# A change to a kernel

A Trainium2 kernel in raw Bass. Each change is traced through the code before it is run; then its result is given, and at the end why.

## The inputs

From the reference program:

~~~python
D_MODEL = 2048
BATCH = 1
SEQ = 512
DEPTH = 2
D_MIX = D_MODEL
BR = D_MIX // 4
CONV_A_WIDTH = 3
ATT_HEADS = 8
ATT_HEAD_DIM = BR // ATT_HEADS
DILATIONS = ((128, 1), (512, 4), (2048, 16))
BLK = 128
REL_BUCKETS = 32
REL_MAX_DIST = 2048
LRU_HEADS = 8
LRU_HEAD_DIM = BR // LRU_HEADS
CONV_C_WIDTH = 4
LRU_C = 8.0
S5_CH = 16
S5_GROUPS = BR // S5_CH
S5_STATE = 64
N_IN = 4 * BR + 4 * BR + 2 * BR + 2 * BR
ALPHA = (2 * DEPTH) ** 0.25
BETA = (8 * DEPTH) ** -0.25
LN_EPS = 1e-5
kernel_name = "hybrid_parallel_conv_dilattn_rglru_s5"
~~~

The reference program's inputs, by name, type and shape:

~~~text
x: float32 [1, 512, 2048]
c: float32 [1, 2048]
rel_bias: float32 [32, 8]
w_ada: float32 [2, 2048, 6144]
b_ada: float32 [2, 6144]
w_in: float32 [2, 2048, 6144]
conv_a: float32 [2, 3, 512]
conv_c: float32 [2, 4, 512]
conv_c_b: float32 [2, 512]
lru_wa: float32 [2, 8, 64, 64]
lru_ba: float32 [2, 512]
lru_wx: float32 [2, 8, 64, 64]
lru_bx: float32 [2, 512]
lru_lambda: float32 [2, 512]
s5_lam_re: float32 [2, 32, 64]
s5_lam_im: float32 [2, 32, 64]
s5_log_dt: float32 [2, 32]
s5_b_re: float32 [2, 32, 64, 16]
s5_b_im: float32 [2, 32, 64, 16]
s5_c_re: float32 [2, 32, 16, 64]
s5_c_im: float32 [2, 32, 16, 64]
s5_d: float32 [2, 512]
s5_w_glu: float32 [2, 512, 512]
s5_b_glu: float32 [2, 512]
w_out: float32 [2, 2048, 2048]
ln_g: float32 [2, 2048]
ln_b: float32 [2, 2048]
~~~

## The kernel

This version passes the check below. Parts that the changes do not touch are left out, as marked.

~~~python
import math
from contextlib import ExitStack
import numpy as np
import concourse.bass as bass
from concourse import mybir
F32 = mybir.dt.float32
F32R = mybir.dt.float32r
I32 = mybir.dt.int32
ALU = mybir.AluOpType
ACT = mybir.ActivationFunctionType
AX_X = mybir.AxisListType.X
P = 128
D = 2048
S = 512
DEPTH = 2
BR = D // 4
KT = D // P
CT = BR // P
ST = S // P
N_IN = 12 * BR
HEADS = 8
HD = BR // HEADS
# ... lines 23 to 26 left out
ALPHA = (2 * DEPTH) ** 0.25
# ... lines 28 to 31 left out
LRU_C = 8.0
GELU_C = math.sqrt(2 / math.pi)
UNITS = ("d_u", "c_x", "q", "k", "v", "c_g", "d_g", "a_c", "a_x", "b_g", "a_g", "a_b")
COLUMN = dict(a_b=0, a_c=1, a_x=2, a_g=3, q=4, k=5, v=6, b_g=7, c_x=8, c_g=9, d_u=10, d_g=11)
# ... lines 36 to 42 stand in the diff
OUT_K = (4, 5, 2, 3, 0, 1, 6, 7)
AHEAD_OF_GLU = 6
EARLY_K = [2 * kk + j for kk in OUT_K[:AHEAD_OF_GLU] for j in range(2)]
OP_PLACE = {2 * kk + j: 2 * i + j for i, kk in enumerate(OUT_K) for j in range(2)}
ADA_RING = 4
PRO_RING = 7
# ... lines 49 to 65 left out
    def __init__(self, sem, per=0, first=0):
        self.sem, self.per, self.first, self.local = sem, per, first, 0
    def at(self, n, step=0):
        return step * self.per + (self.first + n)
class Line:
    def __init__(self, eng):
        self.eng, self.step, self.last = eng, 0, None
    def __call__(self, ins, sig, n=1):
        ins.then_inc(sig.sem, n)
        sig.local += n
        self.last = sig
        return ins
    def settle(self):
        self.eng.wait_ge(self.last.sem, self.last.at(self.last.local, self.step))
    def enter(self, step, *sigs):
        self.step = step
        for s in sigs:
            s.local = 0
def trunk(nc, A, out):
# ... lines 85 to 87 left out
    with ExitStack() as ctx:
        def sb(name, shape, dt=F32):
            return ctx.enter_context(nc.sbuf_tensor(name, shape, dt))
        def signal(name, per=0, first=0):
            return Signal(ctx.enter_context(nc.semaphore(name)), per, first)
        op_hi = sb("op_hi", [P, KT, S], F32R)
        op_lo = sb("op_lo", [P, KT, S], F32R)
        y_t = sb("y_t", [P, KT, S])
        z = y_t[:, :, :].rearrange("p (s n) t -> p s (n t)", s=ST)
        raw = sb("raw", [P, NRAW, KH * P])
        w_hi = sb("w_hi", [P, NHL, KH * P], F32R)
        w_lo = sb("w_lo", [P, NHL, KH * P], F32R)
# ... lines 100 to 116 left out
        ident = sb("ident", [P, P])
# ... lines 118 to 129 left out
        hs = sb("hs", [P, 2, KT])
# ... lines 131 to 158 left out
        out_hi = [w_hi[:, 0, :], w_hi[:, 1, :], w_hi_x[:, 0, :], w_hi_x[:, 1, :]]
        out_lo = [w_lo[:, 0, :], w_lo[:, 1, :], w_lo_x[:, 0, :], w_lo_x[:, 1, :]]
# ... lines 161 to 165 left out
        hf = work[:, 16:18, :]
# ... lines 167 to 182 left out
        bank = [ctx.enter_context(nc.psum_tensor(f"bank{i}", [P, S], F32)) for i in range(8)]
# ... lines 184 to 198 left out
        pro_in = [signal(f"pro_in{i}") for i in range(PRO_RING)]
        pro_used = signal("pro_used")
# ... lines 201 to 203 left out
        layers = []
        for l in range(DEPTH):
            s, n = Layer(), f"_{l}"
            s.raw_in = [signal(f"raw_in{i}" + n, HALF // NRAW * 16) for i in range(NRAW)]
            s.hi_done = signal("hi_done" + n, HALF)
            s.hi_used = signal("hi_used" + n, HALF, NHL)
            s.neg_done = signal("neg_done" + n, HALF)
            s.lo_in = [signal(f"lo_in{i}" + n, HALF // NHL * 16) for i in range(NHL)]
            s.raw_used = signal("raw_used" + n, HALF, NRAW)
            s.mm_done = signal("mm_done" + n, HALF, NHL)
# ... lines 214 to 219 left out
            s.scale_sum = signal("scale_sum" + n) if l < DEPTH - 1 else None
# ... lines 221 to 235 left out
            s.ada = KT * len(ADA_CHUNKS[l])
            s.ada_in = [signal(f"ada_in{i}" + n, s.ada // ADA_RING * 16) for i in range(ADA_RING)]
            s.ada_used = signal("ada_used" + n, s.ada, ADA_RING)
            s.from_one = [s.c_done, s.p_copy, s.pv_done, s.step_end, *s.gate_used, *s.free]
# ... lines 240 to 245 stand in the diff
            s.glu_mm = signal("glu_mm" + n)
            s.glu_t = signal("glu_t" + n)
            s.diag = signal("diag" + n)
# ... lines 249 to 251 left out
            s.ln_in = signal("ln_in" + n) if l == DEPTH - 1 else None
# ... lines 253 to 257 left out
            s.xn = signal("xn" + n)
            layers.append(s)
        w_in_v = A["w_in"].rearrange("l (k p) n -> l p k n", p=P)
# ... lines 261 to 268 left out
        def unit_copied(eng, s, name, ct):
            u = UNITS.index(name)
# ... lines 271 to 273 left out
        def _(sp):
# ... lines 275 to 288 left out
            for l in range(DEPTH):
                parameters(l)
            for a in range(4 * KT):
                chunk, k = a // KT, a % KT
# ... lines 293 to 302 left out
                if a >= PRO_RING:
                    sp.wait_ge(pro_used.sem, a - PRO_RING + 1)
                sp.dma_start(pro_ring[(a - 1) % PRO_RING],
                             w_ada_v[0, k, :, 0:4 * BR * 2].rearrange("p (i n) -> p i n", i=2)
# ... lines 307 to 317 stand in the diff
                    for i, name in enumerate(("s5_b_re", "s5_b_im")):
                        src = A[name][l].rearrange("(s g) p c -> (g p) s c", g=2)
                        sp.dma_start(s5_raw[:, i, :].rearrange("p (s c) -> p s c", s=SQ),
                                     src[:, step * SQ:(step + 1) * SQ, :]).then_inc(s.s5_in.sem, 16)
# ... lines 322 to 333 left out
                def bias_loads(step):
                    if step:
                        sp.wait_ge(s.to_act.sem, s.to_act.at(2, step - 1))
                    elif l:
                        sp.wait_ge(layers[l - 1].mm_done.sem, layers[l - 1].mm_done.at(W_OUT, CT))
                    for h in range(2):
                        sp.dma_start(bias_t[:, h, :], bias_d[step * 2 + h]).then_inc(s.mix_in.sem, 16)
                def ada_load(a, step, src):
                    sp.wait_ge(s.ada_used.sem, s.ada_used.at(a + 1 - ADA_RING, step))
                    sp.dma_start(ada_in[:, a % ADA_RING, :], src).then_inc(s.ada_in[a % ADA_RING].sem, 16)
# ... lines 344 to 354 stand in the diff
                                sp.wait_ge(pro_used.sem, 4 * KT)
                            s5_loads(0)
                            lru_loads(0)
                            bias_loads(0)
                        if step < CT - 1:
# ... lines 360 to 363 left out
                        for place in range(ADA_PLACES):
                            if max(3 * place // 2 + 1, 1 + place, 2 - step) == n:
                                for a in range(place * per_place, (place + 1) * per_place):
                                    of, part = ADA_CHUNKS[l][a // KT]
                                    ada_load(a, step, w_ada_v[of, a % KT, :, step * S + part * P:(step + 1) * S + part * P])
                    if step < CT - 1:
                        s5_loads(step + 1)
                def scale_pair(pair):
                    for a in (2 * pair, 2 * pair + 1):
                        at = 16 * P + S * (a // KT)
                        ada_load(a, CT, w_ada_v[l + 1, a % KT, :, at:at + S])
                for n in range(W_OUT):
                    chunk, kk = n // 8, OUT_K[n % 8]
                    sp.wait_ge(s.raw_used.sem, s.raw_used.at(n + 1 - NRAW, CT))
                    sp.dma_start(raw[:, n % NRAW, :].rearrange("p (k n) -> p k n", k=2),
                                 w_out_v[l, :, 2 * kk:2 * kk + 2, chunk * S:(chunk + 1) * S])\
                        .then_inc(s.raw_in[n % NRAW].sem, 16)
                    for pair in range(CT * KT // 2 if l < DEPTH - 1 else 0):
                        if n == (pair if pair < 2 else PAIRS_AT[pair - 2] + NRAW):
                            scale_pair(pair)
                    if n == NRAW - 1:
                        sp.wait_ge(s.step_end.sem, s.step_end.at(0, CT))
                        sp.dma_start(w_glu, A["s5_w_glu"][l].rearrange("(k p) n -> p k n", p=P))\
                            .then_inc(s.glu_in.sem, 16)
                    if n == 10:
                        sp.wait_ge(s.op_hi.sem, 2 * KT)
                        sp.wait_ge(s.op_lo.sem, 2 * KT)
# ... lines 391 to 394 left out
                    for i, name in ((0, "ln_g"), (1, "ln_b")):
                        if l and n == 11 + i:
                            sp.wait_ge(s.gb_mm.sem, 4)
                            sp.dma_start(ln_prev[:, i, :], A[name][l - 1].partition_broadcast(P))\
                                .then_inc(s.z_in.sem, 16)
                        if l == DEPTH - 1 and n == 10 + ST + i:
# ... lines 401 to 406 stand in the diff
                else:
                    for t in range(ST):
                        sp.wait_ge(s.xn.sem, t + 1)
# ... lines 410 to 412 left out
        def _(pool):
            for sig in (*layers[0].from_one, *layers[1].from_one):
                pool.sem_inc(sig.sem, 1)
            pool.memset(ident[:, :], 0.0).then_inc(const_done.sem, 1)
# ... lines 417 to 419 left out
            pool.affine_select(out=ident[:, :], in_=ident[:, :], compare_op=ALU.not_equal, fill=1.0, base=0,
# ... lines 421 to 439 left out
            last = S - 1
            near = last - P
# ... lines 442 to 448 left out
            while d < S:
# ... lines 450 to 453 left out
                row_op(pool.tensor_copy(brow[:, 0, last - e:last - d + 1],
# ... lines 455 to 457 left out
            for l, s in enumerate(layers):
                pool.sem_inc(s.raw_used.sem, NRAW)
                def split_lo(n, step, ahead=0):
# ... lines 461 to 468 stand in the diff
                    pool.wait_ge(s.hf_done.sem, k + 1)
                    pool.tensor_tensor(op_lo[:, k, :], hf[:, k % 2, :], op_hi[:, k, :].bitcast(F32),
                                       ALU.subtract).then_inc(s.op_lo.sem, 1)
                for step in range(CT):
                    for n in range(2, HALF):
                        split_lo(n, step)
                    split_lo(0, step, 1)
                    split_lo(1, step, 1)
        @block.scalar
        def _(act):
            act.wait_ge(setup_dve.sem, 1)
            act.activation(cond[:, :], ada_b[:, 0, 48:64], ACT.Tanh, scale=0.5).then_inc(setup_act.sem, 1)
# ... lines 481 to 484 left out
            act.activation(tmp[:, 0, :, :], tmp[:, 0, :, :], ACT.Tanh, scale=0.5).then_inc(setup_act.sem, 1)
            act.activation(tmp[:, 5, :, :], tmp[:, 1, :, :], ACT.Sin, scale=TWO_PI).then_inc(setup_act.sem, 1)
            act.activation(tmp[:, 6, :, :], tmp[:, 1, :, :], ACT.Sin, scale=TWO_PI / 2).then_inc(setup_act.sem, 1)
            act.wait_ge(setup_dve.sem, 4)
            act.activation(tmp[:, 3, :, 0:4], tmp[:, 3, :, 0:4], ACT.Ln).then_inc(setup_act.sem, 1)
            act.wait_ge(setup_act.sem, 7)
            act.activation(tmp[:, 4, :, 0:4], tmp[:, 3, :, 0:4], ACT.Tanh, scale=0.5).then_inc(setup_act.sem, 1)
# ... lines 492 to 497 stand in the diff
                    act.wait_ge(slot.sem, slot.at(16 * (n // NRAW + 1), step) + ahead * slot.per)
                    act.wait_ge(s.hi_used.sem, s.hi_used.at(n + 1 - NHL, step) + ahead * HALF)
                    act.activation(w_hi[:, n % NHL, :], raw[:, n % NRAW, :], ACT.Copy).then_inc(s.hi_done.sem, 1)
                    act.wait_ge(s.mm_done.sem, s.mm_done.at(n + 1 - NHL, step) + ahead * HALF)
# ... lines 502 to 517 stand in the diff
                    def unit(name):
                        u = UNITS.index(name)
                        act.wait_ge(s.mm_done.sem, s.mm_done.at(2 * u + 2, ct))
                        return bank[u % 2][:, :], s.free[u % 2]
                    def copy(name, dst, scale=1.0):
                        ps, free = unit(name)
                        act.activation(dst, ps, ACT.Copy, scale=scale).then_inc(free.sem, 1)
                    def gate(name, i, use):
                        ps, free = unit(name)
                        act.wait_ge(s.gate_used[i].sem, s.gate_used[i].at(use, ct))
                        act.activation(gt[:, i, :], ps, ACT.Tanh, scale=0.5)
                        act.activation(gx[:, i, :], ps, ACT.Copy).then_inc(free.sem, 1)
                    def exps(h):
                        act.wait_ge(s.to_act.sem, s.to_act.at(2, ct))
                        for t in range(ST):
                            i = ST * h + t
                            e = act.activation(prob_of[h][t], prob_of[h][t], ACT.Exp, bias=soft[:, 1, i:i + 1],
                                               scale=1.0, accum_out=soft[:, 2, i:i + 1])
                        e.then_inc(s.from_act.sem, 1)
                    def p_copy(g):
# ... lines 538 to 542 left out
                        for h in range(2):
                            act.wait_ge(s.full[5 + h].sem, s.full[5 + h].at(1 + ST + g + 1, ct))
                            act.activation(p_t[h][g % 2][:, 0:n], bank[5 + h][:, 0:n], ACT.Copy).then_inc(s.p_copy.sem, 1)
                    def lru():
                        act.wait_ge(s.full[5].sem, s.full[5].at(1, ct))
                        act.wait_ge(s.full[6].sem, s.full[6].at(1, ct))
                        act.activation(lru_s[0], bank[5][:, :], ACT.Tanh, scale=0.5,
                                       bias=lru_c[:, l, bass.ds(ct + 4, 1)]).then_inc(s.free[5].sem, 1)
                        act.activation(lru_s[1], bank[6][:, :], ACT.Tanh, scale=0.5,
                                       bias=lru_c[:, l, bass.ds(ct + 8, 1)]).then_inc(s.free[6].sem, 1)
                        act.wait_ge(s.free[5].sem, s.free[5].at(1, ct))
                        act.activation(lru_s[0], lru_s[0], ACT.Tanh, scale=lru_c[:, l, bass.ds(ct, 1)],
# ... lines 555 to 557 left out
                    def rotation():
                        act.wait_ge(s.to_act.sem, s.to_act.at(1, ct))
                        act.activation(rot[:, 0, :, :], rot[:, 0, :, :], ACT.Sin, scale=TWO_PI)
                        act.activation(rot[:, 1, :, :], rot[:, 1, :, :], ACT.Sin, scale=-TWO_PI,
# ... lines 562 to 565 left out
                    for n in range(2, HALF):
# ... lines 567 to 589 left out
                        if n == 14:
                            act.wait_ge(s.full[7].sem, s.full[7].at(s.full[7].per, ct))
                            act.wait_ge(s.pv_done.sem, s.pv_done.at(0, ct))
                            act.activation(work[:, 10, :], bank[7][:, :], ACT.Copy).then_inc(s.free[7].sem, 1)
# ... lines 594 to 612 left out
                    act.activation(gel, gel, ACT.Tanh, scale=GELU_C).then_inc(s.from_act.sem, 1)
                def split_out(n):
                    slot = s.raw_in[n % NRAW]
                    act.wait_ge(slot.sem, slot.at(16 * (n // NRAW + 1), CT))
                    if slot_of(n) < NHL:
                        act.wait_ge(s.hi_used.sem, s.hi_used.at(before(n), CT))
                        act.wait_ge(s.raw_used.sem, s.raw_used.at(before(n), CT))
                    act.activation(out_hi[slot_of(n)], raw[:, n % NRAW, :], ACT.Copy).then_inc(s.hi_done.sem, 1)
                def late_op_hi(m):
                    act.wait_ge(s.d_done.sem, m + 1)
                    act.activation(op_hi[:, 12 + m, :], glu_t[:, m, :], ACT.Copy).then_inc(s.op_hi.sem, 1)
                act.wait_ge(s.mm_done.sem, s.mm_done.at(0, CT))
                for k in EARLY_K:
                    if k == 8:
                        act.wait_ge(s.gate_used[0].sem, s.gate_used[0].at(1, CT - 1))
                    if k == 4:
                        act.wait_ge(s.gate_used[0].sem, s.gate_used[0].at(2, CT - 1))
                    if k == 0:
                        act.wait_ge(s.gate_used[1].sem, s.gate_used[1].at(2, CT - 1))
                    act.activation(op_hi[:, k, :], y_t[:, k, :], ACT.Copy).then_inc(s.op_hi.sem, 1)
                for n in range(2, AHEAD_OF_GLU + NHL):
                    split_out(n)
                for m in range(4):
                    act.wait_ge(s.glu_mm.sem, m + 1)
                    act.activation(glu_t[:, m, :], bank[4 + m][:, :], ACT.Tanh, scale=0.5,
# ... lines 638 to 640 left out
                for c in range(4):
                    act.wait_ge(s.gb_mm.sem, c + 1)
                    act.activation(gate_b[:, c, :], bank[4 + c][:, :], ACT.Copy).then_inc(s.gb.sem, 1)
                    if c == 0:
                        late_op_hi(3)
# ... lines 646 to 651 stand in the diff
        @block.tensor
        def _(pe):
            def turn(out_, in_, sig):
                n = in_.shape[0]
                return pe.transpose(out_, in_, ident[0:n, 0:n]).then_inc(sig.sem, 1)
            pe.wait_ge(const_done.sem, 14)
            pe.wait_ge(row_dma.sem, 16 * 15 * DEPTH)
            for l in range(DEPTH):
# ... lines 660 to 663 left out
            for l in range(DEPTH):
# ... lines 665 to 671 left out
            def channels(s, ks):
                for k in ks:
                    if k >= 4:
                        pe.wait_ge(s.hf_done.sem, k - 3)
                    for t in range(ST):
                        mm = pe.transpose(bank[3 + k % 4][:, P * t:P * (t + 1)], z[:, t, P * k:P * (k + 1)], ident[:, :])
                    mm.then_inc(s.h_bank.sem, 1)
            pe.wait_ge(x_io.sem, 16)
            for chunk in range(4):
                channels(layers[0], range(4 * chunk, 4 * chunk + 4))
                pe.wait_ge(pro_used.sem, KT * (chunk + 1))
                for j in range(8):
                    mm = pe.matmul(bank[7][:, j:j + 1], pro_acc[chunk % 2][:, j // 4, P * (j % 4):P * (j % 4 + 1)],
# ... lines 685 to 699 stand in the diff
                        mm.then_inc(s.full[b].sem, 1)
                    def s5_turn():
                        pe.wait_ge(s.bb_done.sem, s.bb_done.at(1, ct))
                        is_free(4, 0)
                        for i in range(2):
                            pe.transpose(bank[4][:, P * i:P * (i + 1)],
                                         s5_bb[:, i, :, :, :].rearrange("p a b c -> p (a b c)"), ident[:, :])
                        for i in range(2):
                            mm = pe.transpose(bank[4][:, P * (2 + i):P * (3 + i)],
                                              s5_cc[:, i, :, :].rearrange("p a b -> p (a b)"), ident[:, :])
# ... lines 710 to 735 left out
                    def scores(t):
# ... lines 737 to 742 left out
                        for w in (slice(0, n // 2), slice(n // 2, n)):
                            for h in range(2):
                                heads = slice(64 * h, 64 * h + 64)
# ... lines 746 to 749 left out
                    def p_turn(g):
                        for h in range(2):
# ... lines 752 to 755 left out
                            for kb in TURNS[g]:
                                for t in range(kb, ST):
                                    at = TURN_AT[kb] + P * (t - kb)
                                    mm = pe.transpose(bank[5 + h][:, at:at + P], prob_of[h][t][:, P * kb:P * (kb + 1)],
                                                      ident[:, :])
                            fill(5 + h, mm)
                    def weigh(g):
# ... lines 763 to 765 left out
                        for kb in TURNS[g]:
                            n = P * (ST - kb)
                            for w in (slice(0, n // 2), slice(n // 2, n)) if kb % 2 else (slice(0, n),):
# ... lines 769 to 775 left out
                    def v_turn():
                        unit_copied(pe, s, "v", ct)
                        is_free(7, 0)
                        for t in range(ST):
                            mm = pe.transpose(bank[7][:, P * t:P * (t + 1)], v_t[:, P * t:P * (t + 1)], ident[:, :])
# ... lines 781 to 790 left out
                    between = [[] for _ in range(HALF)]
# ... lines 792 to 798 left out
                    for t, at in enumerate((9, 10, 12, 13)):
                        put(at, scores, t)
                    put(11, v_turn)
                    for g, (at_turn, at_weigh) in enumerate(((16, 18), (18, 20), (20, 22))):
# ... lines 803 to 809 stand in the diff
                        pe.wait_ge(s.hi_done.sem, s.hi_done.at(n + 1, ct))
                        o = bank[u % 2][:, :]
                        for j in range(KH):
                            k, w = half * KH + j, slice(P * j, P * (j + 1))
                            if u == 0:
                                pe.wait_ge(s.op_lo.sem, k + 1)
                            pe.matmul(o, w_hi[:, n % NHL, w], op_hi[:, k, :], start=k == 0, stop=False)
                            mm = pe.matmul(o, w_hi[:, n % NHL, w], op_lo[:, k, :], start=False, stop=False)
                        mm.then_inc(s.hi_used.sem, 1)
                        lo_ready(n, ct)
                        for j in range(KH):
                            k, w = half * KH + j, slice(P * j, P * (j + 1))
                            mm = pe.matmul(o, w_lo[:, n % NHL, w], op_hi[:, k, :], start=False, stop=k == KT - 1)
                            if j == 0:
                                mm.then_inc(s.raw_used.sem, 1)
# ... lines 825 to 830 stand in the diff
                    pe.wait_ge(s.glu_in.sem, 16)
                    pe.wait_ge(s.step_end.sem, s.step_end.at(0, CT))
                    for m in range(4):
                        for k in range(4):
# ... lines 835 to 837 left out
                def gate_rows():
                    for c in range(4):
                        pe.wait_ge(s.diag.sem, c + 1)
                        pe.wait_ge(s.glu_t.sem, c + 1)
                        pe.matmul(bank[4 + c][:, :], ones[:, :], diag[c], start=True, stop=True)\
# ... lines 843 to 848 stand in the diff
                            ready = s.op_lo if x is op_lo else s.op_hi
                            pe.wait_ge(ready.sem, KT + OP_PLACE[k] + 1)
# ... lines 851 to 857 stand in the diff
                        lo_ready(n, CT)
                    else:
                        pe.wait_ge(s.raw_used.sem, s.raw_used.at(n + 1, CT))
                for n in range(BY_TOKENS):
# ... lines 862 to 867 left out
                    pe.wait_ge(s.hi_done.sem, s.hi_done.at(n + 1, CT))
                    if n < NHL:
                        for t in range(ST):
                            out_mm(n, t, op_hi, out_hi)
                        w_lo_ready(n)
                        for t in range(ST):
                            mm = out_mm(n, t, op_hi, out_lo)
                        mm.then_inc(s.mm_done.sem, 1)
                        for t in range(ST):
                            mm = out_mm(n, t, op_lo, out_hi)
                        mm.then_inc(s.hi_used.sem, 1)
                        continue
                    for t in range(ST):
                        if c >= 2 and i == 0:
                            pe.wait_ge(s.y_used.sem, 4 * (c - 2) + t + 1)
                        out_mm(n, t, op_hi, out_hi)
                        mm = out_mm(n, t, op_lo, out_hi)
                    mm.then_inc(s.hi_used.sem, 1)
                    w_lo_ready(n)
                    for t in range(ST):
                        mm = out_mm(n, t, op_hi, out_lo)
                        if i == 7 and t < ST - 1:
                            mm.then_inc(s.y_mm.sem, 1)
                    mm.then_inc(s.mm_done.sem, 1)
                for t in range(ST):
                    for n in range(BY_TOKENS, W_OUT):
# ... lines 894 to 904 stand in the diff
                if l < DEPTH - 1:
                    pe.wait_ge(s.ada_used.sem, s.ada_used.at(4 * KT, CT))
                    pe.wait_ge(s.y_used.sem, 12)
# ... lines 908 to 912 left out
        def branch_loop(dve, l, s, line, own, tt, ts, stt, repeat):
            ADD, SUB, MUL = ALU.add, ALU.subtract, ALU.mult
            pr = {name: at for name, (at, _) in ROWS.items()}
            with dve.Fori(0, CT) as ct:
# ... lines 917 to 922 left out
                def ada(*counts):
                    for _ in range(counts[l] if counts else 0):
                        a = pieces[0]
                        pieces[0] += 1
                        chunk, k = a // KT, a % KT
# ... lines 928 to 932 left out
                        else:
                            ts(acc, src, cond[:, 0:1], MUL).then_inc(s.ada_used.sem, 1)
# ... lines 935 to 1103 left out
                dve.sem_inc(s.gate_used[0].sem, 1)
                s.gate_used[0].local += 1
                own(silu2(1, "a_g", gx[:, 1, :]), s.own)
                dve.wait_ge(s.mm_done.sem, s.mm_done.at(HALF, ct))
# ... lines 1108 to 1120 left out
        def _(dve):
# ... lines 1122 to 1125 left out
            def tt(o, a, b, op):
                return dve.tensor_tensor(o, a, b, op)
            def ts(o, a, s1, op0, s2=None, op1=None):
                if op1 is None:
                    return dve.tensor_scalar(o, a, s1, None, op0)
                return dve.tensor_scalar(o, a, s1, s2, op0, op1)
# ... lines 1132 to 1135 left out
            ADD, SUB, MUL = ALU.add, ALU.subtract, ALU.mult
# ... lines 1137 to 1139 left out
            for s in layers:
                dve.sem_inc(s.ada_used.sem, ADA_RING)
            sched = Signal(param_own.sem, 0, 0)
            own(dve.tensor_copy(j_row[:, :], j_int[:, :]), sched)
            dve.wait_ge(row_dma.sem, 16 * 15 * DEPTH)
# ... lines 1145 to 1160 left out
            def preparation():
# ... lines 1162 to 1199 left out
                own(ts(tmp[:, 4, :, 4:8], tmp[:, 4, :, 0:4], -1.0, MUL, 1.0, ADD), sched)
                own(dve.reciprocal(tmp[:, 4, :, 4:8], tmp[:, 4, :, 4:8]), sched)
                own(stt(tmp[:, 4, :, 0:4], tmp[:, 4, :, 0:4], 2.0, tmp[:, 4, :, 4:8], MUL, MUL), sched)
                own(tt(tmp[:, 4, :, 4:8], tmp[:, 2, :, 0:4], tmp[:, 4, :, 0:4], SUB), sched)
                own(ts(tmp[:, 4, :, 0:4], tmp[:, 4, :, 0:4], 1.0, ADD), sched)
# ... lines 1205 to 1208 left out
                own(ts(lru_c[:, :, 0:4], tmp[:, 3, :, 0:4], LRU_C / 4, MUL), sched)
                r = ROWS["lru_ba"][0]
                own(ts(lru_c[:, :, 4:12], par[:, :, r:r + 8], 0.5, MUL), sched)
                r = ROWS["s5_b_glu"][0]
                own(ts(glu_hb[:, :, :], par[:, :, r:r + 4], 0.5, MUL), sched)
            parameters()
            def conditioned(chunk):
                dve.wait_ge(pro_sum.sem, chunk + 1)
                w, sums = slice(4 * chunk, 4 * chunk + 4), bank[7]
                own(tt(hs[:, 1, w], sums[:, 0:4], ada_b[:, 0, w], ADD), sched)
                line(stt(hs[:, 0, w], sums[:, 4:8], 1.0, ada_b[:, 0, 16 + 4 * chunk:20 + 4 * chunk], ADD, ADD), first_hs)
            first_hs = Signal(layers[0].hs.sem, 0, 0)
            for chunk in range(4):
                acc = pro_acc[chunk % 2]
                for k in range(KT):
                    a = KT * chunk + k
# ... lines 1225 to 1228 left out
                    dve.wait_ge(pro_in[(a - 1) % PRO_RING].sem, 16 * (a // PRO_RING + 1))
                    if k:
                        dve.wait_ge(pro_used.sem, a)
                        op = stt(acc, pro_ring[(a - 1) % PRO_RING], cond[:, k:k + 1], acc, MUL, ADD)
                    else:
                        op = ts(acc, pro_ring[(a - 1) % PRO_RING], cond[:, 0:1], MUL)
                    op.then_inc(pro_used.sem, 1)
            conditioned(3)
            for l, s in enumerate(layers):
                if l:
                    pre = Signal(s.pre.sem, 0, 0)
                    g, b = ROWS["ln_g"][0], ROWS["ln_b"][0]
                    dve.wait_ge(layers[l - 1].scale_sum.sem, 1)
                    own(tt(ada_t[:, l, 16:32], bank[0][:, 0:16], ada_b[:, l, 16:32], ADD), pre)
                    own(ts(hs[:, 0, :], ada_t[:, l, 16:32], 1.0, ADD), pre)
# ... lines 1244 to 1249 stand in the diff
                post = Signal(s.post.sem, 0, 0)
                def split_lo(n):
                    dve.wait_ge(s.hi_done.sem, s.hi_done.at(n + 1, CT))
                    if slot_of(n) < NHL:
                        dve.wait_ge(s.mm_done.sem, s.mm_done.at(before(n), CT))
                    tt(out_lo[slot_of(n)], raw[:, n % NRAW, :], out_hi[slot_of(n)].bitcast(F32), SUB)\
                        .then_inc(s.raw_used.sem, 1)
                def scale_pair(pair):
                    for a in (2 * pair, 2 * pair + 1):
                        c, k, ring = a // KT, a % KT, s.ada_in[a % ADA_RING]
                        src = ada_in[:, a % ADA_RING, :]
                        dve.wait_ge(ring.sem, ring.at(16 * (a // ADA_RING + 1), CT))
                        if k:
                            dve.wait_ge(s.ada_used.sem, s.ada_used.at(a, CT))
                            stt(scale_acc[c], src, cond[:, k:k + 1], scale_acc[c], MUL, ADD).then_inc(s.ada_used.sem, 1)
                        else:
                            ts(scale_acc[c], src, cond[:, 0:1], MUL).then_inc(s.ada_used.sem, 1)
                def normed(c, t):
                    w = slice(S * c, S * (c + 1))
                    own(tt(z[:, t, w], z[:, t, w], ln_prev[:, 0, w], MUL), post)
                    own(tt(z[:, t, w], z[:, t, w], ln_prev[:, 1, w], ADD), post)
                def evict(c, t):
                    w = slice(S * c, S * (c + 1))
                    if t < ST - 1:
                        dve.wait_ge(s.y_mm.sem, 3 * c + t + 1)
                    else:
                        dve.wait_ge(s.mm_done.sem, s.mm_done.at(8 * (c + 1), CT))
# ... lines 1277 to 1282 left out
                def split_op(k):
                    dve.wait_ge(s.op_hi.sem, KT + OP_PLACE[k] + 1)
                    y = glu_t[:, k - 12, :] if k >= 12 else y_t[:, k, :]
                    tt(op_lo[:, k, :], y, op_hi[:, k, :].bitcast(F32), SUB).then_inc(s.op_lo.sem, 1)
                def gate_diag(c):
                    tt(diag[c].rearrange("p (a b) -> p a b", a=4),
                       ident[:, :].unsqueeze(1).to_broadcast([P, 4, P]),
# ... lines 1290 to 1296 left out
                for i in range(NHL):
                    dve.wait_ge(s.lo_in[i].sem, s.lo_in[i].at(16, CT))
                    dve.sem_inc(s.raw_used.sem, 1)
# ... lines 1300 to 1338 left out
                for t in range(ST):
# ... lines 1340 to 1347 left out
                    norm.then_inc(s.xn.sem, 1)
                dve.wait_ge(s.xn.sem, ST)
# ... lines 1350 to 1364 left out
~~~

## The check

Each version is built for the chip and then run in the instruction-level simulator with its race detector on. The run must end, and the outputs must be finite and agree with the reference within bounds. A version can fail by a data race, a semaphore race, a deadlock, NaN or inf, wrong values, a read of memory that it has not written, or a refusal by the build. The simulator fills memory that was never written with NaN and refuses most reads of bytes that still belong to an earlier tile.

## Change 1, to the kernel above

~~~diff
--- before.py
+++ after.py
@@ -36,7 +36,7 @@
 HALF = 2 * len(UNITS)
 KH = KT // 2
 NRAW, NHL = 3, 2
-FIRST_SPLIT = (12, 12)
+FIRST_SPLIT = 12
 W_OUT = 32
 BY_TOKENS = 28
 PAIRS_AT = [n for n in range(2, 26) for _ in range(2 if 9 <= n <= 12 or 21 <= n <= 24 else 1)]
@@ -240,6 +240,7 @@
             s.h_bank = signal("h_bank" + n)
             s.hs = signal("hs" + n)
             s.hf_done = signal("hf_done" + n)
+            s.hf_odd = signal("hf_odd" + n) if l else None
             s.op_hi = signal("op_hi_done" + n)
             s.op_lo = signal("op_lo_done" + n)
             s.glu_in = signal("glu_in" + n)
@@ -307,11 +308,14 @@
                              [:, :, chunk * S:(chunk + 1) * S]).then_inc(pro_in[(a - 1) % PRO_RING].sem, 16)
             sp.wait_ge(bias_done.sem, HEADS)
             sp.dma_start(bias_d.rearrange("h p t -> p h t"), work[:, 8:16, :]).then_inc(bias_io.sem, 16)
+            def raw_load(l, step, n):
+                s, at = layers[l], step * P + COLUMN[UNITS[n // 2]] * BR
+                sp.wait_ge(s.raw_used.sem, s.raw_used.at(n + 1 - NRAW, step))
+                sp.dma_start(raw[:, n % NRAW, :].rearrange("p (k n) -> p k n", k=KH),
+                             w_in_v[l, :, (n % 2) * KH:(n % 2 + 1) * KH, at:at + P])\
+                    .then_inc(s.raw_in[n % NRAW].sem, 16)
+            sp.wait_ge(pro_used.sem, 4 * KT - PRO_RING + NRAW)
             for l, s in enumerate(layers):
-                if l == 0:
-                    sp.wait_ge(pro_used.sem, 4 * KT - PRO_RING + NRAW)
-                else:
-                    sp.wait_ge(layers[l - 1].raw_used.sem, layers[l - 1].raw_used.at(W_OUT, CT))
                 def s5_loads(step):
                     if step:
                         sp.wait_ge(s.c_done.sem, s.c_done.at(SQ, step - 1))
@@ -344,11 +348,8 @@
                 per_place = len(ADA_CHUNKS[l])
                 for step in range(CT):
                     for n in range(HALF):
-                        at = step * P + COLUMN[UNITS[n // 2]] * BR
-                        sp.wait_ge(s.raw_used.sem, s.raw_used.at(n + 1 - NRAW, step))
-                        sp.dma_start(raw[:, n % NRAW, :].rearrange("p (k n) -> p k n", k=KH),
-                                     w_in_v[l, :, (n % 2) * KH:(n % 2 + 1) * KH, at:at + P])\
-                            .then_inc(s.raw_in[n % NRAW].sem, 16)
+                        if l == 0 or step or n >= NRAW:
+                            raw_load(l, step, n)
                         if step == 0 and n == NRAW - 1:
                             if l == 0:
                                 sp.wait_ge(bias_io.sem, 16 * 10)
@@ -401,6 +402,9 @@
                             sp.dma_start(ln_last[i], A[name][l].partition_broadcast(P))\
                                 .then_inc(s.ln_in.sem, 16)
                 if l < DEPTH - 1:
+                    sp.wait_ge(s.raw_used.sem, s.raw_used.at(W_OUT, CT))
+                    for n in range(NRAW):
+                        raw_load(l + 1, 0, n)
                     for t in range(ST):
                         sp.wait_ge(s.xn.sem, t + 1)
                         sp.dma_start(xn_v[:, t, :], z[:, t, :]).then_inc(x_io.sem, 16)
@@ -461,8 +465,11 @@
                     pool.wait_ge(s.neg_done.sem, s.neg_done.at(n + 1, step) + ahead * HALF)
                     pool.dma_start(w_lo[:, n % NHL, :], raw[:, n % NRAW, :], accum_op=ALU.add)\
                         .then_inc(s.lo_in[n % NHL].sem, 16)
-                for k in range(KT):
-                    if k == FIRST_SPLIT[l]:
+                if l:
+                    split_lo(0, 0)
+                    split_lo(1, 0)
+                for k in range(0 if l else KT):
+                    if k == FIRST_SPLIT:
                         split_lo(0, 0)
                         split_lo(1, 0)
                     pool.wait_ge(s.op_hi.sem, k + 1)
@@ -492,6 +499,14 @@
             for h in range(HEADS):
                 act.wait_ge(bias_mm.sem, h + 1)
                 act.activation(work[:, 8 + h, :], bank[3 + h % 4][:, :], ACT.Copy).then_inc(bias_done.sem, 1)
+            def first_splits(s):
+                for n in range(NHL):
+                    act.wait_ge(s.raw_in[n].sem, 16)
+                    act.wait_ge(s.hi_used.sem, NHL)
+                    act.activation(w_hi[:, n, :], raw[:, n, :], ACT.Copy).then_inc(s.hi_done.sem, 1)
+                for n in range(NHL):
+                    act.wait_ge(s.mm_done.sem, NHL)
+                    act.activation(w_lo[:, n, :], raw[:, n, :], ACT.Copy, scale=-1.0).then_inc(s.neg_done.sem, 1)
             for l, s in enumerate(layers):
                 def split_hi(n, step, ahead=0):
                     slot = s.raw_in[n % NRAW]
@@ -502,16 +517,18 @@
                     act.activation(w_lo[:, n % NHL, :], raw[:, n % NRAW, :], ACT.Copy, scale=-1.0)\
                         .then_inc(s.neg_done.sem, 1)
                 for k in range(KT):
-                    if k == FIRST_SPLIT[l]:
+                    if l == 0 and k == FIRST_SPLIT:
                         split_hi(0, 0)
                         split_hi(1, 0)
                     act.wait_ge(s.h_bank.sem, k + 1)
                     act.wait_ge(s.hs.sem, 1 if l else k // 4 + 1)
-                    if k >= 2:
-                        act.wait_ge(s.op_lo.sem, k - 1)
                     scale, shift = hs[:, 0, k:k + 1], hs[:, 1, k:k + 1]
                     act.activation(op_hi[:, k, :], bank[3 + k % 4][:, :], ACT.Identity, scale=scale, bias=shift)\
                         .then_inc(s.op_hi.sem, 1)
+                    if l and k % 2:
+                        continue
+                    if k >= 2:
+                        act.wait_ge(s.op_lo.sem, k - 1)
                     act.activation(hf[:, k % 2, :], bank[3 + k % 4][:, :], ACT.Identity, scale=scale, bias=shift)\
                         .then_inc(s.hf_done.sem, 1)
                 with act.Fori(0, CT) as ct:
@@ -646,6 +663,8 @@
                 for n in range(AHEAD_OF_GLU + NHL, W_OUT):
                     split_out(n)
                 for t in range(ST):
+                    if l < DEPTH - 1 and t == ST - 1:
+                        first_splits(layers[l + 1])
                     act.wait_ge(s.var.sem, t + 1)
                     act.activation(mv[:, t, 2:3], mv[:, t, 1:2], ACT.Sqrt, bias=consts[:, 1:2], scale=1.0)\
                         .then_inc(s.std.sem, 1)
@@ -685,15 +704,46 @@
                                    ones[:, 0:1], start=True, stop=True)
                 mm.then_inc(pro_sum.sem, 1)
             for l, s in enumerate(layers):
-                pe.sem_inc(s.mm_done.sem, NHL)
-                pe.sem_inc(s.hi_used.sem, NHL)
-                if l:
-                    pe.wait_ge(layers[l - 1].xn.sem, ST)
-                    channels(s, range(KT))
+                if l == 0:
+                    pe.sem_inc(s.mm_done.sem, NHL)
+                    pe.sem_inc(s.hi_used.sem, NHL)
                 def lo_ready(n, step):
                     slot = s.lo_in[n % NHL]
                     pe.wait_ge(slot.sem, slot.at(16 * (n // NHL + 1), step))
-                with pe.Fori(0, CT) as ct:
+                def channel(k):
+                    if k >= 4:
+                        pe.wait_ge(s.op_hi.sem, k - 3)
+                        if k % 2:
+                            pe.wait_ge(s.hf_odd.sem, (k - 5) // 2 + 1)
+                        else:
+                            pe.wait_ge(s.hf_done.sem, (k - 4) // 2 + 1)
+                    for t in range(ST):
+                        mm = pe.transpose(bank[3 + k % 4][:, P * t:P * (t + 1)], z[:, t, P * k:P * (k + 1)], ident[:, :])
+                    mm.then_inc(s.h_bank.sem, 1)
+                def first_unit():
+                    pe.wait_ge(layers[l - 1].xn.sem, ST)
+                    for k in range(4):
+                        channel(k)
+                    pe.wait_ge(s.hi_done.sem, s.hi_done.at(2))
+                    for k in range(KT):
+                        n, j = k // KH, k % KH
+                        w = slice(P * j, P * (j + 1))
+                        pe.wait_ge(s.op_hi.sem, k + 1)
+                        pe.matmul(bank[0][:, :], w_hi[:, n, w], op_hi[:, k, :], start=k == 0, stop=False)
+                        if j == 0:
+                            lo_ready(n, 0)
+                        if k + 4 < KT:
+                            channel(k + 4)
+                        pe.wait_ge(s.op_lo.sem, k + 1)
+                        mm = pe.matmul(bank[0][:, :], w_hi[:, n, w], op_lo[:, k, :], start=False, stop=False)
+                        if j == KH - 1:
+                            mm.then_inc(s.hi_used.sem, 1)
+                        mm = pe.matmul(bank[0][:, :], w_lo[:, n, w], op_hi[:, k, :], start=False, stop=k == KT - 1)
+                        if j == 0:
+                            mm.then_inc(s.raw_used.sem, 1)
+                        if j == KH - 1:
+                            mm.then_inc(s.mm_done.sem, 1)
+                def step(ct, begun=False):
                     def is_free(b, use):
                         pe.wait_ge(s.free[b].sem, s.free[b].at(use, ct))
                     def fill(b, mm):
@@ -803,7 +853,9 @@
                         put(at_weigh, weigh, g)
                         put(at_turn, p_turn, g)
                     put(HALF - 1, ada_sum)
-                    for n in range(HALF):
+                    if begun:
+                        first_unit()
+                    for n in range(2 if begun else 0, HALF):
                         u, half = n // 2, n % 2
                         if half == 0:
                             is_free(u % 2, u // 2)
@@ -825,6 +877,10 @@
                         mm.then_inc(s.mm_done.sem, 1)
                         for part in between[n]:
                             part()
+                if l:
+                    step(0, True)
+                with pe.Fori(1 if l else 0, CT) as ct:
+                    step(ct)
                 for b in range(4):
                     pe.wait_ge(s.free[b].sem, s.free[b].at(0, CT))
                 def glu():
@@ -843,6 +899,7 @@
                             .then_inc(s.gb_mm.sem, 1)
                 def out_mm(n, t, x, w):
                     c, i = n // 8, n % 8
+                    last = W_OUT - 2 if c == 3 and t == ST - 1 else 8 * c + 7
                     for j in range(2):
                         k = 2 * OUT_K[i] + j
                         if c == 0 and t == 0:
@@ -851,7 +908,7 @@
                         mm = pe.matmul(bank[4 * (c % 2) + t][:, :], x[:, k, P * t:P * (t + 1)],
                                        w[slot_of(n)][:, S * j:S * (j + 1)],
                                        start=i == 0 and j == 0 and x is op_hi and w is out_hi,
-                                       stop=i == 7 and j == 1 and w is out_lo)
+                                       stop=n == last and j == 1 and w is out_lo)
                     return mm
                 def w_lo_ready(n):
                     if n < NHL:
@@ -894,11 +951,15 @@
                         if t == 0:
                             pe.wait_ge(s.hi_done.sem, s.hi_done.at(n + 1, CT))
                         out_mm(n, t, op_hi, out_hi)
-                        out_mm(n, t, op_lo, out_hi)
-                    for n in range(BY_TOKENS, W_OUT):
+                        mm = out_mm(n, t, op_lo, out_hi)
+                    if l < DEPTH - 1 and t == ST - 1:
+                        mm.then_inc(layers[l + 1].hi_used.sem, NHL)
+                    for n in (28, 31, 29, 30) if t == ST - 1 else range(BY_TOKENS, W_OUT):
                         if t == 0:
                             pe.wait_ge(s.raw_used.sem, s.raw_used.at(n + 1, CT))
                         mm = out_mm(n, t, op_hi, out_lo)
+                        if l < DEPTH - 1 and t == ST - 1 and n == W_OUT - 1:
+                            mm.then_inc(layers[l + 1].mm_done.sem, NHL)
                     if t < ST - 1:
                         mm.then_inc(s.y_mm.sem, 1)
                 mm.then_inc(s.mm_done.sem, W_OUT - BY_TOKENS)
@@ -1244,6 +1305,17 @@
                     own(tt(hs[:, 1, :], par[:, l - 1, b:b + 16], hs[:, 0, :], MUL), pre)
                     own(tt(hs[:, 1, :], hs[:, 1, :], ada_t[:, l, 0:16], ADD), pre)
                     tt(hs[:, 0, :], par[:, l - 1, g:g + 16], hs[:, 0, :], MUL).then_inc(s.hs.sem, 1)
+                    dve.wait_ge(s.hs.sem, 1)
+                    for k in range(KT):
+                        if k % 2:
+                            dve.wait_ge(s.h_bank.sem, k + 1)
+                            ts(hf[:, 1, :], bank[3 + k % 4][:, :], hs[:, 0, k:k + 1], MUL, hs[:, 1, k:k + 1], ADD)\
+                                .then_inc(s.hf_odd.sem, 1)
+                            dve.wait_ge(s.hf_odd.sem, k // 2 + 1)
+                        else:
+                            dve.wait_ge(s.hf_done.sem, k // 2 + 1)
+                        dve.wait_ge(s.op_hi.sem, k + 1)
+                        tt(op_lo[:, k, :], hf[:, k % 2, :], op_hi[:, k, :].bitcast(F32), SUB).then_inc(s.op_lo.sem, 1)
                 dve.wait_ge(s.op_lo.sem, KT)
                 dve.wait_ge(s.op_hi.sem, KT)
                 branch_loop(dve, l, s, line, own, tt, ts, stt, repeat)
~~~

### Trace

1. Hunks in order.
- `FIRST_SPLIT` becomes one number.
- Layer 1 gains semaphore `hf_odd`.
- SP: `raw_load` is factored out. Layer 1's loads n=0..2 move ahead of the `xn` stores.
- Pool: layer 1 does only `split_lo(0,0)` and `split_lo(1,0)`.
- ACT: `first_splits` fills `w_hi`/`w_lo` slots 0 and 1 for layer 1. Odd channels skip `hf`.
- PE: layer 1's base counts of `mm_done` and `hi_used` come from layer 0's last matmuls. `channel`, `first_unit` and `step` are new, and `Fori` starts at 1.
- `out_mm`: new `stop`, and t=3 runs lo parts as 28, 31, 29, 30.
- DVE: layer 1 computes odd `hf` from PSUM and all of `op_lo`.

2. SP. Does the early load overwrite live `raw`? It waits for `raw_used.at(W_OUT, CT)` of layer 0. DVE's `split_lo(n)` increments this on its read of `raw`, after `hi_done`, so ACT's read is over too. Inside `raw_load`, n=0,1,2 need layer 1 counts 1, 2, 3. Pool supplies `sem_inc(s.raw_used.sem, NRAW)` after its layer 0 loop, with no dependence on `xn`. Load n=3 needs 4, PE's first release. The guard `l == 0 or step or n >= NRAW` avoids loading twice, and still reaches the `n == NRAW - 1` block.

3. Slots released at the end of layer 0. `slot_of` is left out. `split_out` waits for `hi_used` and `raw_used` only when `slot_of(n) < NHL`, which fits extra slots 2 and 3 being used once, by 29 and 30, with 28 and 31 in slots 0 and 1. This is inference from the wait. `hi_used` +2 rides on the t=3 op_lo × out_hi matmul of n=31, the last reader of any hi slot. `mm_done` +2 rides on n=31 in the order 28, 31, after both low slots have been read. The Trainium skill's TensorE page says matmuls complete in program order, so each increment covers the earlier reads.

4. `stop`. For c=3, t=3, `last` is 30, the final one issued. For t<3 it is 31, and for c<3 it is 8c+7, as before. `start` still falls at i=0. The final `mm_done` +4 sits on n=30's matmul, a different instruction from n=31's, so `evict(3,3)` waits for the complete sum.

5. ACT `first_splits`. Can it block? Before t=3's `var` wait it needs `raw_in` 16, `hi_used` 2 and `mm_done` 2. SP loads before waiting on `xn`, and PE's t=3 matmuls need nothing from ACT's later `std`. No cycle. Counts afterwards are `hi_done` 2 and `neg_done` 2. ACT's `split_hi(2)` in the loop needs `hi_used.at(1)` = 3, the increment at k=7 of `first_unit`. Pool's two DMAs wait on `neg_done` 1 and 2 and raise `lo_in[0]`, `lo_in[1]` to 16; `lo_ready(0,0)` and `lo_ready(1,0)` want 16 each.

6. PE and the channel banks. Channels 0 to 3 go to banks 3 to 6 after `xn` 4, so layer 0's banks have been evicted. At k=0: `op_hi` 1, hi matmul, `lo_ready(0)`, then channel 4 overwrites bank 3 after `op_hi` 1 and `hf_done` 1, which are channel 0's two readers. At k=1, channel 5 overwrites bank 4 after `op_hi` 2 and `hf_odd` 1. At k=7, channel 11 overwrites bank 6 after `op_hi` 8 and `hf_odd` (11-5)//2+1=4, which is channel 7's. At k=11, channel 15 needs `op_hi` 12 and `hf_odd` 6, channel 11's. At k=12 no channel remains. All reuse is covered.

7. Deadlock among PE, ACT and DVE. ACT k=2 writes `hf[0]` after `op_lo` 1. DVE k=0 needs `hf_done` 1 and `op_hi` 1, both present. ACT k=4 needs `h_bank` 5 from trip 0 and `op_lo` 3; DVE k=1 and k=2 need `h_bank` 2, `op_hi` 2 and 3, `hf_done` 2. ACT k=14 needs `op_lo` 13, and DVE k=12 needs `hf_done` 7, reached at ACT k=12. PE trip k waits for `op_lo` k+1 only after issuing channel k+4, so it never holds back what DVE needs. The chain advances.

8. Operands. `ts(hf, bank, hs[:,0,k], MUL, hs[:,1,k], ADD)` matches `ts`'s argument order, with one PSUM input and fp32 scalars. The scalars were written on DVE, and `dve.wait_ge(s.hs.sem, 1)` closes that read-after-write; `hf[1]` is closed by the `hf_odd` wait. `hf[0]` is reused only after `op_lo` k-1. `hf[1]` has its reader and next writer both on DVE, a strict FIFO by the skill, with `op_hi` and `hf_done` waits between. Two roundings instead of one change only the lowest bits.

9. Bank 0. `first_unit` drops `is_free(0,0)`. That count is 1, which Pool gives at the start, so nothing is lost. The old content is the scale sum, read by DVE before `hs`; PE's first matmul needs `op_hi` 1, hence `hs` 1. Interleaved transposes touch banks 3 to 6, not bank 0. Banks 3 to 6 are free afterwards, since trip 15 waits for `op_lo` 16.

10. Do two engines meet in one bank? For odd k, ACT reads bank 3+k%4 after `h_bank` k+1, and DVE's `ts` reads it after the same `h_bank` k+1. DVE's `op_hi` k+1 wait stands after `ts`, not before. At k=5 both can be held by `h_bank` 6 and start together. The skill's PSUM page counts reads against reads as a collision on silicon, with wrong data. So this is a true hazard there. In the check, both accesses are reads and change no bytes; whether its detector reports a read pair is not shown by the printed lines. This stays open.

11. Skipped parts. `first_unit` replaces n=0 and 1, so `between[0]` and `between[1]` would not run at step 0. The visible `put` calls use 9 to 13, 16 to 22 and HALF-1. Lines 792 to 798 are left out and cannot be judged. With `step(0, True)` the expressions `at(use, ct)` take 0, and `Fori(1, CT)` does the other three, so per-step counts match the other engines.

12. Weighing. Counts, slot releases, accumulation flags and the three-engine handshake all close. The riskiest new access is DVE's odd read of banks 4 and 6 beside ACT's read. Its overwrite is closed by `pe.wait_ge(s.hf_odd.sem, (k - 5) // 2 + 1)`, while the read pair itself is unordered. If the check counts that pair as a bank conflict, B is met first; if only conflicts involving a write count, nothing printed fails. The forecast leans to a pass, with B as the main alternative.

Verdict before the run: it passes the check (chance of passing: 60 in 100).

### Result

The version failed with a data race.

~~~text
PsumBankConflict: PSUM bank conflict (core 0): DVE READ(bank4) and the earlier Activation READ(bank4) both use PSUM bank 4, partitions 0-31, and nothing orders them: the earlier instruction is Activation instruction #469 and engine DVE is only synchronized with Activation instructions through #468.
Prior Instruction I-2584 : ACT Activation wait:S[hs_1]>=1 out=[dt.float32r@op_hi_set+512:[[8192, 128], [1, 512]]] in=[dt.float32@bank4_set:[[512, 128], [1, 512]], dt.float32@hs_set+17:[[32, 128], [1, 1]], dt.float32@hs_set+1:[[32, 128], [1, 1]], 0] func=ActivationFunctionType.Identity  update:S[op_hi_done_1]++1
Current Instruction I-9826 : DVE TensorScalarPtr wait:S[h_bank_1]>=2 out=[dt.float32@work_set+8704:[[10240, 128], [1, 512]]] in=[dt.float32@bank4_set:[[512, 128], [1, 512]], dt.float32@hs_set+1:[[32, 128], [1, 1]], dt.float32@hs_set+17:[[32, 128], [1, 1]]] op0=AluOpType.mult reverse0=False op1=AluOpType.add reverse1=False apply_transpose=False is_tensor_scalar_addr=False is_scalar_tensor_tensor=False is_tensor_tensor_scan=False negate_second_output=False  update:S[hf_odd_1]++1
~~~

## Trying a fix

Step 10 found this pair. Activation #469 (I-2584) is channel k=1's `op_hi` read; DVE I-9826 is its `ts`, released by `h_bank_1` >= 2, both on bank 4. The `ts` needs `op_hi` k+1 first, for every odd k, hence also bank 6.

~~~diff
--- before.py
+++ after.py
@@ -1310,4 +1310,5 @@
                         if k % 2:
                             dve.wait_ge(s.h_bank.sem, k + 1)
+                            dve.wait_ge(s.op_hi.sem, k + 1)
                             ts(hf[:, 1, :], bank[3 + k % 4][:, :], hs[:, 0, k:k + 1], MUL, hs[:, 1, k:k + 1], ADD)\
                                 .then_inc(s.hf_odd.sem, 1)
~~~

The added wait puts each odd DVE read after Activation's only read of that bank. Activation's next read there follows `h_bank` k+5, which PE raises after `hf_odd`, so that side is ordered too. No cycle arises: an odd `op_hi` needs only its own transpose and earlier ACT work, and that asks for `op_lo` of at most k-2, already issued by DVE. The left-out `put` lines and the reuse of `hf[:, 1, :]` remain the risk. Chance of passing: 80 in 100.

The patched version failed with a data race.

~~~text
RaceCondition: Single-core race (core 0)
WRITE(work) without proper synchronization with prior op READ(work) which is DVE instruction #1297, but this WRITE is only synchronized with DVE instructions through #1296.
Prior Instruction I-9830 : DVE TensorTensor wait:S[op_hi_done_1]>=2 out=[dt.float32r@op_lo_set+512:[[8192, 128], [1, 512]]] in=[dt.float32@work_set+8704:[[10240, 128], [1, 512]], dt.float32@op_hi_set+512:[[8192, 128], [1, 512]]] op=AluOpType.subtract  update:S[op_lo_done_1]++1
[cut]
~~~

### A second try, on top of the first

The first fault is gone: the bank 4 report no longer appears, and another fault that it hid shows. The message, cut after the prior instruction, names a WRITE of `work` against the READ by DVE #1297 (I-9830), the k=1 subtract, which reads `hf[:, 1, :]` and raises `op_lo_done_1`. The writer is likely the `ts` for k=3, which reuses `hf[:, 1, :]`. Its waits give no completion of #1297: the k=2 `hf_done` rests on `op_lo` >= 1, the k=0 subtract only, and `hf_odd` 1 covers only the earlier `ts`. DVE's issue order, on which step 8 relied, is not accepted. The change's `ts` line set it off. Before each odd `ts`, `op_lo` >= k supplies completion of every earlier subtract. Even slots already wait on ACT.

~~~diff
--- before.py
+++ after.py
@@ -1309,4 +1309,5 @@
                     for k in range(KT):
                         if k % 2:
+                            dve.wait_ge(s.op_lo.sem, k)
                             dve.wait_ge(s.h_bank.sem, k + 1)
                             dve.wait_ge(s.op_hi.sem, k + 1)
~~~

At odd k, DVE has already issued subtracts 0 to k-1, so `op_lo` reaches k without needing anything behind this wait, and no deadlock follows. All increments made so far are counted, so no later one races the wait. Every write to `hf[:, 1, :]` then follows its last read. The remaining risk lies past k=3, which neither run is shown to have reached: the `between` lists of trip 0 and the left-out step code. Chance of passing: 75 in 100.

The patched version passed the check.

The passing run confirms both orders under the check; it was not run on a chip. The cut message does not print the writer, so the `ts` for k=3 was inferred; the pass, with only the wait before each odd `ts` added, bears that out. The `op_hi` wait cures the bank conflict and gives up the overlap of the two reads. The `op_lo` wait cures the rewrite of `hf[:, 1, :]` but orders more than needed: k-1 already counts subtract k-2, while k also holds `ts` for subtract k-1. For odd k the `h_bank` wait and the later `op_hi` wait are now redundant.

## Why change 1 failed

The deciding rule is on the PSUM page of the Trainium skill and in the first message: two engines on one bank × quadrant must be ordered, reads against reads included. In the passing kernel ACT alone read what these channel transposes wrote, both for `op_hi` and `hf`.

The second run adds a rule: the check wants a completed wait or an explicit drain between a read and a rewrite of the same bytes even where both are on DVE. Before the change, ACT's wait for `op_lo` k-1 ahead of each `hf` write gave that order against Pool's subtract.

On a chip. The first conflict is exposed there too: the page measures `PSUM_COLLISION` and wrong read data when such reads overlap. How often they would overlap here was not run.

The trace in hindsight. Step 10 found the exact pair and then left it open: "both accesses are reads and change no bytes; whether its detector reports a read pair is not shown". That assumed a bank conflict might need a write. The PSUM page it cited counts reads against reads, and the result shows that the check reports such a pair, filed as a data race. Step 12 should have forecast a failure by this bank conflict. The message reports the pair at k=1, on `h_bank` 2. Step 12 was also wrong that the three-engine handshake closes and that, if only conflicts involving a write count, "nothing printed fails": the rewrite of `hf[:, 1, :]` fails too.

Step 8 closed `hf[1]` by queue order "with `op_hi` and `hf_done` waits between". Those waits do not reach the read at k-2: ACT's `hf` at k-1 waited only for `op_lo` k-2, whereas that read signals `op_lo` k-1. The run after the first try reported this race, and the patched version waits for `op_lo` k, which includes that count. The counts in steps 5, 6 and 7 recount correctly.

To carry over. When a change moves one of two reads of a PSUM bank to another engine, look for a semaphore that orders the two reads with each other: a shared wait on the producer can release both at once, and overlapping reads of one bank × quadrant by two engines already collide.
